# A change to a kernel

A Trainium2 kernel in raw Bass. Each change is traced through the code before it is run; then its result is given, and at the end why.

## The inputs

From the reference program:

~~~python
D_MODEL = 1024
BATCH = 1
SEQ = 512
DEPTH = 2
CHUNK = 64
Q_BLOCK = 128
HEAD_DIM = 64
N_HEADS_TOTAL = D_MODEL // HEAD_DIM
N_HEADS_B = N_HEADS_TOTAL // 4
N_HEADS_A = (N_HEADS_TOTAL - N_HEADS_B) // 2
N_HEADS_C = N_HEADS_TOTAL - N_HEADS_A - N_HEADS_B
DIFF_QK_DIM = HEAD_DIM // 2
DIFF_V_DIM = HEAD_DIM
WIDTH_A = N_HEADS_A * HEAD_DIM
WIDTH_B = N_HEADS_B * DIFF_V_DIM
WIDTH_C = N_HEADS_C * HEAD_DIM
B_QK_WIDTH = N_HEADS_B * 2 * DIFF_QK_DIM
D_MIX = WIDTH_A + WIDTH_B + WIDTH_C
IN_COLS = 3 * WIDTH_A + 2 * B_QK_WIDTH + WIDTH_B + 3 * WIDTH_C
LEFT_CHUNKS = 8
BAND = (LEFT_CHUNKS + 1) * CHUNK
REL_CLIP = 128
D_FF = 2816
NORM_EPS = 1e-6
NEG_INF = -1e30
FFN_RESIDUAL_WEIGHT = 0.5
N_META = 16
GROUP_HEAD_DIM = 64
D_MIX_2 = D_MODEL
ATTN_HEADS = 8
ATTN_HEAD_DIM = 64
D_ATTN = ATTN_HEADS * ATTN_HEAD_DIM
D_CONV = D_MIX_2 // 4
D_SC = D_MIX_2 - D_ATTN - D_CONV
CONV_KERNEL = 31
SC_KERNEL = 3
FFN_KERNEL = 3
RMS_EPS = 1e-6
LN_EPS = 1e-5
D_IN = sum(IN_SPLITS)
def setup_inputs(seed=0):
    out = dict(first_inputs(seed))
    for name, value in second_inputs(seed + 1).items():
        if name != "x":
            out[name + "_2"] = value
    return out
def setup_inputs(seed=0):
    import zlib
    import numpy as np
    out = dict(_drawn_inputs(seed))
    spreads = {}
    factors = {'diff_lambda_q1': 2.984,
     'diff_lambda_k1': 7.104,
     'a_dw_b_2': 4.28,
     'a_ln_g_2': 2.871,
     'a_ln_b_2': 8.0}
    for name, (base, spread) in spreads.items():
        noise = np.random.default_rng([zlib.crc32(name.encode()), seed]).standard_normal(out[name].shape)
        drawn = base * np.exp(spread * noise) if base else spread * noise
        out[name] = __import__('jax').numpy.asarray(drawn.astype(out[name].dtype))
    for name, factor in factors.items():
        out[name] = (out[name] * factor).astype(out[name].dtype)
    return out
~~~

## The kernel

This version passes the check below. Parts that the changes do not touch are left out, as marked.

~~~python
import math
from contextlib import ExitStack
import concourse.bass as bass
from concourse import mybir
F32 = mybir.dt.float32
F32R = mybir.dt.float32r
ALU = mybir.AluOpType
ACT = mybir.ActivationFunctionType
AX = mybir.AxisListType
P = 128
D = 1024
KD = D // P
FF = 2816
KF = FF // P
SEQ = 512
META = 16
LEAD = 4
LAYERS = 2
PAIR = 2 * P
# ... lines 20 to 31 left out
KINDS = "AAABBCCC"
# ... lines 33 to 37 left out
UNITS1 = 32
# ... lines 39 to 60 left out
QB = 5
# ... lines 62 to 103 left out
def schedule1():
    n = UNITS1
    steps = [Step() for s in range(n + LAG1 + 1)]
    for s, st in enumerate(steps):
        st.pv = []
# ... lines 109 to 114 left out
        if s > LAG1:
            st.pv = [s - LAG1 - 1]
            if st.pv[0] % 4 == 3:
                st.pairs = [st.pv[0] // 4]
# ... lines 119 to 126 left out
    for st in steps:
        st.parts = [st.tiles[0:2], st.tiles[2:4], st.tiles[4:]]
        st.done_in = [[g for g, t in part if t == 7] for part in st.parts]
        st.done = [g for part in st.done_in for g in part]
# ... lines 131 to 134 left out
    for st in steps:
# ... lines 136 to 143 left out
TEV1 = t_events1(STEPS1)
# ... lines 145 to 159 left out
def schedule2():
    steps = [Step() for s in range(UNITS2 + 3)]
    items = [("h", g, hf, t) for g in range(8, PW2) for hf in range(2) for t in range(8)]
    for s, st in enumerate(steps):
        st.sc = s if s < UNITS2 else None
        st.tr = s - 2 if 2 <= s < UNITS2 + 2 else None
        st.pv = s - 3 if s >= 3 else None
        st.vt = s // QB if s % QB == 1 and s < UNITS2 else None
        st.sums = SUMS_STEP.get(s, (None, None, None))
# ... lines 169 to 171 left out
        st.parts = [tiles[:a], tiles[a:c], tiles[c:]]
        st.pw = False
# ... lines 174 to 181 left out
    for st in steps:
        parts = [i for part in st.parts for i in part]
        st.halves = [(i[1], i[2]) for i in parts if i[0] == "h" and i[3] == 7]
        st.done = [g for g, hf in st.halves if hf == 1] + ([PW2] if ("w", 1, 1) in parts else [])
# ... lines 186 to 188 left out
    for st in steps:
# ... lines 190 to 197 left out
    return sum(k is not None for st in STEPS2[:step] for k in st.sums)
# ... lines 199 to 230 left out
def program(nc, I, out):
    with ExitStack() as ctx:
# ... lines 233 to 236 left out
        TM = SEQ + META
# ... lines 238 to 248 left out
        SS = sb("S", [P, 6, TM + META])
        S = [SS[:, i, :] for i in range(6)]
        r = sb("r", [P, TM])
        par = sb("par", [P, PAR_COLS])
        ident = sb("ident", [P, P])
# ... lines 254 to 267 left out
        tbias_dram = nc.dram_tensor("tbias_scratch", (LAYERS * 6, P, SEQ), F32).ap()
        rev_dram = nc.dram_tensor("rev_scratch", (LAYERS * 6, 640), F32).ap()
        ps = ctx.enter_context(nc.psum_tensor("ps", [P, 8, 512], F32))
# ... lines 271 to 285 left out
        m1 = Record()
        m1.ohi = ab("m1_ohi", [P, KD, SEQ], F32R)
        m1.olo = ab("m1_olo", [P, KD, SEQ], F32R)
        m1.q = [ab(f"m1_q{i}", [P, SEQ]) for i in range(2)]
        m1.k = [ab(f"m1_k{i}", [P, SEQ]) for i in range(2)]
        m1.vt = [ab(f"m1_vt{i}", [P, SEQ]) for i in range(2)]
        m1.v = [ab(f"m1_v{i}", [P, 4, P]) for i in range(2)]
        m1.w = [ab(f"m1_w{i}", [P, 4, SEQ]) for i in range(3)]
        m1.scan = ab("m1_scan", [P, 2, SEQ + 1])
        m1.pt = [ab(f"m1_pt{i}", [P, 2, 4, P]) for i in range(2)]
        m1.slope = ab("m1_slope", [P, 4, P], F32R)
        m1.nmax = [ab(f"m1_nmax{i}", [P, 4]) for i in range(3)]
        m1.sums = [ab(f"m1_sums{i}", [P, 4]) for i in range(3)]
        m1.inv = [ab(f"m1_inv{i}", [P, 4]) for i in range(3)]
        m1.c1 = [ab(f"m1_c1{i}", [P, 2]) for i in range(3)]
        m1.nlam = ab("m1_nlam", [P, 1])
        tb = y[:, :, :].rearrange("p k t -> p (k t)")[:, 0:6 * SEQ].rearrange("p (h c) -> p h c", h=6)
        m1.ob, m1.sqb, m1.rb = tb[:, 0:2, :], tb[:, 2:4, :], tb[:, 4:6, :]
# ... lines 304 to 323 left out
        m2.pt = [ab(f"m2_pt{i}", [P, 2, 4, P]) for i in range(2)]
# ... lines 325 to 375 left out
        def semaphores(b):
# ... lines 377 to 389 left out
            s.scores_free = sem(f"{b}_scores_free")
# ... lines 391 to 468 left out
        s_rev, s_revd, s_tbias, s_mask = sem("s_rev"), sem("s_revd"), sem("s_tbias"), sem("s_mask")
# ... lines 470 to 474 left out
        CR = 2
# ... lines 476 to 493 left out
        def gain(col, l, c):
            return par[:, bass.ds(l * KD + (col + c), 1)]
        def load_raw(sp, b, g, slot, src, shape):
# ... lines 497 to 499 left out
            sp.dma_start(dst, src.rearrange("(k p) c -> p k c", p=P)).then_inc(b.s.weights_landed[slot], 16)
        def split_hi(act, b, g, g2, slot, n=1024, into=None):
# ... lines 502 to 505 left out
            act.activation(into[:, 0:n], raw[slot][:, 0:n], ACT.Copy).then_inc(b.s.weights_hi, 1)
# ... lines 507 to 515 left out
        def tile_mm(pe, b, bank, slot, wcol, hi, lo, first, last):
            wh, wl = (whi[slot], wlo[slot]) if isinstance(slot, int) else slot
            wh, wl = wh[:, wcol:wcol + P], wl[:, wcol:wcol + P]
            for n, (t0, w) in enumerate(halves(b)):
                o = ps[:, bank + n, 0:w]
                pe.matmul(o, wh, hi[:, t0:t0 + w], start=first, stop=False)
# ... lines 522 to 556 left out
        def part_mm(pe, o, wh, wl, hi, lo, first, last):
            pe.matmul(o, wh, hi, start=first, stop=False)
# ... lines 559 to 580 left out
        def pe_first(pe, b, g, gb, tiles):
            def view(bank, h, apart=False):
                t0, w = IN[g][h]
                return ps[:, bank, t0:t0 + w] if b.nh == 1 and not apart else ps[:, bank + h, 0:w]
# ... lines 585 to 624 left out
        def act_norm(act, idx, bank, dst, bias=None):
            act.wait_ge(e.norm_sums, idx)
            src, log = (ps[:, bank, 0:dst.shape[1]], dst) if isinstance(bank, int) else (
                bank, dst.rearrange("p (a t) -> p a t", a=2))
            act.activation(log, src, ACT.Ln, bias=eps[:, :] if bias is None else bias,
# ... lines 630 to 636 left out
        def act_pre_norm(act, g, h):
            t0, w = IN[g][h]
            act_norm(act, pre(g, h), sum_bank(g, f"pre {h}") if KIND[g][1] == "1" else spare(g, h), r[:, t0:t0 + w])
            if KIND[g] == "F1":
                act.activation(ye[:, t0:t0 + w], ps[:, sum_bank(g, f"pre {h}"), 0:w], ACT.Copy,
                               bias=EPS * EPS * D / P, scale=EPS / P).then_inc(e.eps_made, 1)
        def act_x_hi(act, g, col, h, p):
# ... lines 644 to 646 left out
            for c in (2 * p, 2 * p + 1):
                ins = act.activation(xhi[:, c, t0:t0 + w], x[:, c, c0:c0 + w], ACT.Copy, scale=gain(col, LAYER[g], c))
# ... lines 649 to 672 left out
        def pool_y(pool, b, g):
            def add(dst, src):
                pool.tensor_tensor(dst, dst, src, ALU.add).then_inc(e.y_summed, 1)
# ... lines 676 to 696 left out
        def act_yevac(act, b, g, m, post_col):
# ... lines 698 to 704 left out
            for o in range(2):
                c = 2 * m + o
                ins = act.activation(tview(b, y[:, c, OFF[g]:OFF[g] + b.T]), pview(b, obank(g, m, o)), ACT.Copy,
                                     scale=gain(post_col, LAYER[g], c))
            ins.then_inc(e.out_free, 1)
        def act_ypart(act, b, g, gb, nq, m, h, post_col):
# ... lines 711 to 720 left out
            b0, step = obank(g, m, 0) + h, obank(g, m, 1) - obank(g, m, 0)
            for o in range(2):
                ins = act.activation(sq[o][:, t0:t0 + w], ps[:, b0 + o * step, 0:w], ACT.Square)
            ins.then_inc(e.y_squared, 1)
            for o in range(2):
                c = 2 * m + o
                ins = act.activation(y[:, c, y0:y0 + w], ps[:, b0 + o * step, 0:w], ACT.Copy,
# ... lines 728 to 771 left out
            sp.dma_start(xin[:, 0:2, :], tokens[:, 0:2, :]).then_inc(s_ld[1], 16)
            load_raw(sp, b, f.gb(0), 0, up_rows(0, 0), (4, PAIR))
            load_raw(sp, b, f.gb(0) + 1, 1, up_rows(0, 1), (4, PAIR))
            sp.dma_start(raw2[:, :].rearrange("p (k c) -> p k c", k=4),
                         up_rows(0, 2).rearrange("(k p) c -> p k c", p=P)).then_inc(s_raw2, 16)
            sp_params(sp)
            sp.dma_start(relin[:, :], I["rel_bias"].rearrange("l h r -> (l h) r")).then_inc(s_ld[3], 16)
            for i, n_ in enumerate(["diff_lambda_q1", "diff_lambda_k1", "diff_lambda_q2", "diff_lambda_k2"]):
                sp.dma_start(lam_in[:, i, :, :].rearrange("p l d -> p (l d)"),
                             I[n_].rearrange("l d -> (l d)").partition_broadcast(P)).then_inc(s_ld[4], 16)
            load_raw(sp, b, f.gb(0) + 3, 1, up_rows(0, 3), (4, PAIR))
            with nc.allow_non_contiguous_dma(reason="sixteen forget biases"):
                sp.dma_start(bf[:, :], I["b_forget_2"].rearrange("l h -> h l")).then_inc(s_ld[5], 16)
        def sp_ffn(sp, b, l, f, first=False):
            def up_rows(i, q):
                W = f.gate if q < 2 else f.up
                return W[bass.ds(l * D + (q % 2) * 512, 512), bass.ds(i * PAIR + f.upoff * (q // 2), PAIR)]
            if first:
                sp_first(sp, b, f, up_rows)
                for q in range(4):
                    load_raw(sp, b, f.gb(l) + 4 + q, q % 2, up_rows(1, q), (4, PAIR))
                sp.wait_ge(s_rev, 2)
                sp.dma_start(rev_dram, rev[:, :]).then_inc(s_revd, 16)
            with sp.Fori(2 if first else 0, UP_ITERS) as i:
                for q in range(4):
# ... lines 797 to 809 stand in the diff
            first = q % 2 == 0
            if first:
                pe.wait_ge(b.s.hidden_free, f.ev(l) + 2 * i + q // 2 + 1)
            apart = isinstance(i, int) and i == 0 and not b.conv
            for o in range(2):
                if o == 1 and between is not None:
                    between()
                for kk in range(4):
                    k = 4 * (q % 2) + kk
                    bank, wcol = 4 * (q // 2) + 2 * o, kk * PAIR + o * P
                    if apart:
                        for h, (t0, w) in enumerate(IN[0]):
                            ins = part_mm(pe, ps[:, bank + h, 0:w], whi[q % 2][:, wcol:wcol + P],
                                          wlo[q % 2][:, wcol:wcol + P], xhi[:, k, t0:t0 + w], xlo[:, k, t0:t0 + w],
                                          False, kk == 3)
                        continue
                    ins = tile_mm(pe, b, bank, q % 2, wcol,
                                  xhi[:, k, :], xlo[:, k, :], first and kk == 0, not first and kk == 3)
            ins.then_inc(b.s.granules_done, 1)
        def pe_strassen(pe, b, l, f, i, q, count):
            n = f.hb(l) // KF
            pe.wait_ge(b.s.weights_split, f.gb(l) + 4 * i + q + 1 + CR)
            pe.wait_ge(b.s.sums_split, STRASSEN_GRAN * n + count)
            pe.wait_ge(b.s.t_lo, 4 * n + 4)
# ... lines 834 to 836 left out
            b0, s2 = 4 * (q // 2), q % 2
# ... lines 838 to 847 left out
            for a in range(2):
                kp = 2 * (q % 2) + a
                for bank, h, first, last, wt, mv in (
# ... lines 851 to 857 left out
                    ins = part_mm(pe, ps[:, b0 + bank, h * hw:h * hw + hw], *wt, *mv,
                                  s2 == 0 and a == 0 and first, s2 == 1 and a == 1 and last)
# ... lines 860 to 938 left out
        def act_ffn(act, b, g, f):
# ... lines 940 to 943 left out
            def first_tap(i, up):
                for o in range(2):
                    act.wait_ge(b.s.up_in, 2 * f.hb(l) + 4 * i + 2 * up + o + 1)
                    act.activation(S[2 + 2 * up + o][:, 0:b.T], S[o][:, 2:2 + b.T], ACT.Copy,
                                   scale=tap(l, 2, 2 * i + o, up)).then_inc(b.s.last_tap, 1)
            n = f.hb(l) // KF
            def sums_hi(count, q):
                act.wait_ge(b.s.sums_made, STRASSEN_GRAN * n + count)
                act.activation(sumhi[q % 2][:, :], wsum[:, :], ACT.Copy).then_inc(b.s.sums_hi, 1)
            def hidden_hi(k):
                act.wait_ge(b.s.hidden_done, f.hb(l) + k + 1)
                act.activation(hhi[:, k, 0:b.T], hf[:, k, 0:b.T], ACT.Copy,
                               scale=-1.0 if k >= 2 * FIRST and k % 2 == 0 else 1.0).then_inc(b.s.hidden_hi, 1)
            def blocks_hi(i, q, count):
                act.wait_ge(b.s.weights_landed[q % 2], 16 * (f.gb2(l) + 2 * i + q // 2) + 16)
                act.wait_ge(b.s.granules_done, gb + 4 * i + q + 1)
                act.activation(blocks(whi[q % 2]), blocks(raw[q % 2]), ACT.Copy).then_inc(b.s.weights_hi, 1)
                sums_hi(count, q)
            def corner(i):
                act.wait_ge(b.s.granules_done, gb + 4 * i + 4 + CR)
                act.wait_ge(b.s.hidden_free, f.ev(l) + 2 * i + 1 + CR)
                act.activation(S[0][:, SEQ // 2:SEQ], ps[:, 4, 0:SEQ // 2], ACT.Copy).then_inc(b.s.corner_out, 1)
            def x_scaled():
                for c in range(KD):
                    ins = act.activation(xg[:, c, :], x[:, c, OFF[g]:OFF[g] + SEQ], ACT.Copy,
                                         scale=gain(PRE[KIND_AT[g]], l, c))
                ins.then_inc(b.s.x_scaled, 1)
            def t_hi(*cs):
                for c in cs:
                    j = T_ORDER[c]
                    act.wait_ge(b.s.t_made, 4 * n + c + 1)
                    act.activation(thi[:, j, :, :], tsum[:, j, :, :], ACT.Copy).then_inc(b.s.t_hi, 1)
# ... lines 976 to 981 left out
            def hidden(i):
# ... lines 983 to 985 left out
                for o in range(2):
                    act.wait_ge(b.s.hidden_done, f.hb(l) + 2 * i + o + 1)
                    act.activation(hhi[:, bass.ds(2 * i + o, 1), 0:b.T].rearrange("p a t -> p (a t)"),
                                   S[4 + o][:, 0:b.T], ACT.Copy).then_inc(b.s.hidden_hi, 1)
# ... lines 990 to 1039 left out
        def out_hi(act, b, g, gb, gb2, qs, j):
# ... lines 1041 to 1051 left out
            elif m == late and q == 0:
                act.wait_ge(b.s.pv_done, (LAYER[g] + 1) * (UNITS1 if b.n == 1 else UNITS2))
            split_hi(act, b, gb + j, gb2 + j // 2, j % 2, n, into)
        def act_out(act, b, g, gb, gb2, qs, first=2):
# ... lines 1056 to 1065 left out
            for j in range(nq * late):
                if j == nq:
                    act.preload_act_table_set("natural_log_exp_and_others")
                if first <= j + 2 < nq * late + 2 * (KIND[g][0] == "F"):
# ... lines 1070 to 1125 left out
        def dve_ffn(dve, b, g, f, ch):
# ... lines 1127 to 1148 left out
            def combine(count):
                hw = SEQ // 2
                b0, d = 4, 4
                def both(bank):
                    return ps[:, b0 + bank, :].rearrange("p (a t) -> p a t", a=2)
# ... lines 1154 to 1165 left out
                ch(dve.tensor_tensor(S[d][:, hw:SEQ], ps[:, b0 + 2, hw:SEQ], u[:, 0, :], ALU.add))
# ... lines 1167 to 1234 left out
            def hidden(i):
                dve.wait_ge(b.s.silu_done, f.hb(l) + 2 * i + 2)
                dve.tensor_tensor(hf[:, bass.ds(2 * i, 2), 0:SEQ], SS[:, 4:6, 0:SEQ], SS[:, 2:4, 0:SEQ],
# ... lines 1238 to 1252 left out
            def own_lo(i):
                for o in range(2):
                    dve.wait_ge(b.s.hidden_hi, f.hb(l) + 2 * i + o + 1)
                    h = bass.ds(2 * i + o, 1)
# ... lines 1257 to 1336 left out
        def dve_out(dve, b, g, gb, qs, ch, first=2):
            nq = len(qs)
            for j in range(first, DOWN_PAIRS * nq):
# ... lines 1340 to 1352 left out
        def act_first(act):
# ... lines 1354 to 1363 left out
            act.activation(whi[2][:, :], raw2[:, :], ACT.Copy).then_inc(b1.s.weights_hi, 1)
# ... lines 1365 to 1367 left out
                for p in range(4):
                    act_x_square(act, 0, h, p)
        def tap(l, k, chunk, up):
            return par[:, bass.ds(l * 132 + chunk + (PAR_FCW + 44 * k + 22 * up), 1)]
        def ffn1(which):
            g0 = 0 if which == 0 else FFN_GRAN + MIX1_GRAN
            return Ffn(
                gb=lambda l: l * b1.GL + g0,
                gb2=lambda l: l * (b1.GL // 2) + g0 // 2,
                ev=lambda l: l * b1.evf_layer + 2 * UP_ITERS * which, hb=lambda l: l * 2 * KF + KF * which,
                gate=I[f"ffn{which + 1}_w_gate"].rearrange("l d f -> (l d) f"),
                up=I[f"ffn{which + 1}_w_up"].rearrange("l d f -> (l d) f"), upoff=0,
                down=I[f"ffn{which + 1}_w_down"].rearrange("l f d -> (l f) d"))
        f1, f2 = ffn1(0), ffn1(1)
        mgb = lambda l: l * b1.GL + FFN_GRAN
        mgb2 = lambda l: l * (b1.GL // 2) + FFN_GRAN // 2
        win1 = I["w_in"].rearrange("l d f -> (l d) f")
        wout1 = I["w_out"].rearrange("l d f -> (l d) f")
        def sp_mix1(sp, l):
            b = b1
            for p in range(8):
                for j in range(3):
                    g = 3 * p + j
                    src = win1[bass.ds(l * D, D), QKV1[p][j]:QKV1[p][j] + P]
# ... lines 1392 to 1398 stand in the diff
                                         s_tb[h // 2], 16)
            sp_wout(sp, b, l, mgb(l) + 24, wout1)
        def sp_wout(sp, b, l, gb, W):
            for m in range(DOWN_PAIRS):
                for q in range(2):
                    src = W[bass.ds(l * D + q * 512, 512), m * PAIR:(m + 1) * PAIR]
                    load_raw(sp, b, gb + 2 * m + q, q, src, (4, PAIR))
        def gbank1(g):
            return g if g < 4 else g % 2
        def sbank(u, h, m):
            return 4 + 2 * h + m if KINDS[u // 4] == "B" else 4 + 2 * (u % 2) + h
# ... lines 1410 to 1415 stand in the diff
            U = l * UNITS1
            TE = l * len(TEV1)
            def gtile(g, t):
                if t == 0:
                    pe.wait_ge(s.weights_split, mgb(l) + g + 1 + CR)
                    if g > 3:
                        pe.wait_ge(s.columns_out, l * 24 + g + 1)
                ins = tile_mm(pe, b, gbank1(g), g % 2, t * P, xhi[:, t, :], xlo[:, t, :], t == 0, t == 7)
                if t == 7:
                    ins.then_inc(s.granules_done, 1)
            def otile(g, t):
                q = g - 24
                o, kk = (t // 4, t % 4) if q == 0 else (t % 2, t // 2)
                if t == 0:
                    pe.wait_ge(s.weights_split, mgb(l) + g + 1 + CR)
                if q == 0 and kk == 0:
                    pe.wait_ge(s.columns_out, l * 24 + 23 + o + CR)
                k = 4 * q + kk
                if o == 0 or q == 0:
                    pe.wait_ge(s.o_hi_out, l * 8 + k + 2)
                    pe.wait_ge(s.o_lo_out, l * 8 + k + 2)
                    if KINDS[k] == "B":
                        pe.wait_ge(s.b_lo, l + 1)
                ins = tile_mm(pe, b, obank(sub, 0, o), g % 2, kk * PAIR + o * P, m1.ohi[:, k, :], m1.olo[:, k, :],
                              k == 0, k == 7)
                if t == 7:
                    ins.then_inc(s.granules_done, 1)
            def fill(tiles):
                for g, t in tiles:
                    (gtile if g < 24 else otile)(g, t)
            def scores(u):
# ... lines 1447 to 1452 stand in the diff
                    for m in range(maps):
                        a = 64 * h + rows * m
                        ins = pe.matmul(ps[:, sbank(u, h, m), 0:n], m1.q[p % 2][a:a + rows, P * j:P * j + P],
                                        m1.k[p % 2][a:a + rows, 0:n], start=True, stop=(maps == 1))
                if kind == "B":
                    pe.wait_ge(s.slopes, l + 1)
                    for h in range(2):
                        for m in range(2):
                            ins = pe.matmul(ps[:, sbank(u, h, m), 0:n], m1.slope[:, 2 * (p - 3) + h, :],
                                            distr[:, SEQ - n:SEQ], start=False, stop=True)
                ins.then_inc(s.scores_done, 1)
            def vtrans(p):
                e = TEV1["v", p]
                pe.wait_ge(s.columns_out, l * 24 + 3 * p + 3 + CR)
                pe.wait_ge(s.transposed_out, TE + e + 1)
                for t in range(4):
                    ins = pe.transpose(ps[:, 2, P * t:P * t + P], m1.vt[p % 2][:, P * t:P * t + P], ident[:, :])
                ins.then_inc(s.transposed, 1)
            def ptrans(u, h):
# ... lines 1472 to 1480 stand in the diff
                pe.wait_ge(s.transposed_out, TE + TEV1["p", u, 1] + 2)
                if u == 0:
                    pe.wait_ge(s.columns_out, l * 24 + 4 + CR)
                if j == 0:
                    pe.wait_ge(s.o_hi_out, l * 8 + p + 1)
                    pe.wait_ge(s.o_lo_out, l * 8 + p + 1)
                for t in range(j + 1):
                    for h in range(2):
                        ins = pe.matmul(ps[64 * h:64 * h + 64, 3, P * j:P * j + P],
                                        m1.v[p % 2][:, t, 64 * h:64 * h + 64], m1.pt[u % 2][:, h, t, :],
                                        start=(t == 0), stop=(t == j))
                ins.then_inc(s.pv_done, 1)
            def norm_sums(c):
                pe.wait_ge(s.b_act_steps, l * 2 + 1)
                pe.wait_ge(s.transposed_out, TE + TEV1["x", c] + 1)
                ins = pe.matmul(ps[:, 2, :], bd[:, :], m1.sqb[:, c, :], start=True, stop=True)
                ins.then_inc(s.transposed, 1)
            if l == 0:
                pe_constants(pe)
            pe_first(pe, b, sub, mgb(l), [[(gbank1(g), t * P, t, t == 0, t == 7) for t in range(8)] for g in range(3)])
# ... lines 1501 to 1506 stand in the diff
                    fill(st.tiles[4:])
                if st.sc is not None:
# ... lines 1509 to 1518 stand in the diff
                    norm_sums(0)
                if st.vt is not None:
                    vtrans(st.vt)
                if st.sc != 0:
                    fill(st.parts[2])
                if st.extra is not None:
                    norm_sums(1)
            for t in range(4, 8):
                otile(25, t)
            pe_out(pe, b, sub, mgb(l) + 24, OUT_Q, m1.ohi, m1.olo, begun=1)
        def act_mix1(act, l):
            b, s = b1, b1.s
            sub = l * 3 + 1
            U = l * UNITS1
            TE = l * len(TEV1)
            def hi_split(g):
                split_hi(act, b, mgb(l) + g, mgb2(l) + g // 2, g % 2)
            hi_split(3)
            split_hi(act, b, mgb(l) + 4, mgb2(l) + 2, 0, into=whi[0])
            act_pre_norm(act, sub, 0)
            act_pre_norm(act, sub, 1)
            def outputs(p_):
                act.wait_ge(s.pv_done, U + 4 * p_ + 4)
                if KINDS[p_] == "B":
                    act.activation(m1.ob[:, p_ - 3, :], ps[:, 3, :], ACT.Copy).then_inc(s.o_hi_out, 1)
                    if p_ == 4:
                        act.wait_ge(s.o_hi_out, l * 8 + p_ + 2)
                        act.activation(m1.sqb[:, :, :], m1.ob[:, :, :], ACT.Square).then_inc(s.b_act_steps, 1)
                else:
                    act.activation(m1.ohi[:, p_, :], ps[:, 3, :], ACT.Copy).then_inc(s.o_hi_out, 1)
            def transposed(v, h):
                nn = unit1(v)[3]
# ... lines 1551 to 1558 stand in the diff
                    act.wait_ge(s.max_done, l * MAX1 + u + 1)
                    for i in range(2):
                        w = m1.w[u % 3][:, i, 0:n]
                        ins = act.activation(w, w, ACT.Exp, bias=m1.nmax[u % 3][:, i:i + 1],
                                             accum_out=m1.sums[u % 3][:, i:i + 1])
                    ins.then_inc(s.exp_done, 1)
                    return
                act.wait_ge(s.transposed, TE + TEV1["p", u - 3, 1] + 1)
                for h in range(2):
                    act.wait_ge(s.max_done, l * MAX1 + 12 + 2 * (u - 12) + h + 1)
                    for m in range(2):
                        ins = act.activation(m1.w[u % 3][:, 2 * m + h, 0:n], ps[:, sbank(u, h, m), 0:n], ACT.Exp,
                                             bias=m1.nmax[u % 3][:, 2 * h + m:2 * h + m + 1],
                                             accum_out=m1.sums[u % 3][:, 2 * m + h:2 * m + h + 1])
                ins.then_inc(s.exp_done, 1)
                act.wait_ge(s.exp_done, U + u + 1)
                act.sem_inc(s.scores_free, 1)
            def sigmoids(u):
                p, j, kind, n = unit1(u)
                w = m1.w[u % 3]
                act.wait_ge(s.scores_done, U + u + 1)
                act.wait_ge(s.transposed, TE + TEV1["p", u - 3, 1] + 1)
                S_ = ps[:, sbank(u, 0, 0):sbank(u, 0, 0) + 2, 0:n]
                act.activation(w[:, 0:2, 0:n], S_, ACT.Sigmoid)
                act.activation(w[:, 2:4, 0:n], S_, ACT.Sigmoid, scale=-1.0).then_inc(s.exp_done, 1)
                act.wait_ge(s.exp_done, U + u + 1)
                act.sem_inc(s.scores_free, 1)
            for h in range(4):
                ins = act.activation(m1.slope[:, h, :], ident[:, :], ACT.Copy, scale=-SLOPE[h])
            ins.then_inc(s.slopes, 1)
# ... lines 1589 to 1601 stand in the diff
                    outputs(p_)
                for g in st.done_in[1]:
                    if g < 24:
                        hi_split(g + 2)
                if st.vt is not None:
                    act.wait_ge(s.transposed, TE + TEV1["v", st.vt] + 1)
                    act.activation(m1.v[st.vt % 2][:, :, :].rearrange("p a b -> p (a b)"), ps[:, 2, :],
                                   ACT.Copy).then_inc(s.transposed_out, 1)
                for g in st.done_in[2]:
                    if g < 24:
                        hi_split(g + 2)
                if st.extra is not None:
                    for c in range(2):
                        act.wait_ge(s.transposed, TE + TEV1["x", c] + 1)
                        act.activation(m1.rb[:, c, :], ps[:, 2, :], ACT.Ln, bias=eps[:, :],
                                       scale=1.0 / 64).then_inc(s.transposed_out, 1)
                    act.wait_ge(s.transposed_out, TE + TEV1["x", 1] + 2)
                    act.activation(m1.rb[:, :, :], m1.rb[:, :, :], ACT.Exp, scale=-0.5).then_inc(s.b_act_steps, 1)
                if n_step == B_NORM + 2:
                    act.wait_ge(s.b_scaled, l + 1)
                    for c in range(2):
                        ins = act.activation(m1.ohi[:, 3 + c, :], m1.ob[:, c, :], ACT.Copy,
                                             scale=par[:, bass.ds(l + PAR_SUBLN, 1)])
                    ins.then_inc(s.b_hi, 1)
            act_out(act, b, sub, mgb(l) + 24, mgb2(l) + 12, OUT_Q)
        def dve_mix1(dve, l, ch):
            b, s = b1, b1.s
            sub = l * 3 + 1
            U = l * UNITS1
            TE = l * len(TEV1)
            def evac(g):
# ... lines 1633 to 1635 left out
                factor = (B_SCALE if KINDS[p] == "B" else 0.125) if j == 0 else 1.0
# ... lines 1637 to 1643 left out
            ch(dve.tensor_copy(m1.nlam[:, 0:1], nlam[:, bass.ds(l, 1)]))
            def weights(u):
                p, j, kind, n = unit1(u)
                w, inv, c1 = m1.w[u % 3], m1.inv[u % 3], m1.c1[u % 3]
                dve.wait_ge(s.exp_done, U + u + 1)
# ... lines 1649 to 1654 left out
            def probabilities(u):
# ... lines 1656 to 1658 left out
                if kind != "B":
                    dve.wait_ge(s.exp_done, U + u + 1)
# ... lines 1661 to 1666 left out
                elif kind == "B":
# ... lines 1668 to 1685 left out
            def logits(u):
# ... lines 1687 to 1693 left out
                dve.wait_ge(s.scores_done, U + u + 1)
                if kind == "A":
                    if u >= 3:
                        dve.wait_ge(s.transposed, TE + TEV1["p", u - 3, 1] + 1)
                    b0 = sbank(u, 0, 0)
                    ch(dve.tensor_tensor(w[:, 0:2, 0:n], ps[:, b0:b0 + 2, 0:n], tb[:, 2 * p:2 * p + 2, SEQ - n:SEQ],
                                         ALU.add))
                    ch.wait()
                    dve.sem_inc(s.scores_free, 1)
                    dve.tensor_reduce(nmax[:, 0:2], w[:, 0:2, 0:n], AX.X, ALU.max, negate=True).then_inc(s.max_done, 1)
                else:
                    for h in range(2):
                        b0 = sbank(u, h, 0)
                        dve.tensor_reduce(nmax[:, 2 * h:2 * h + 2], ps[:, b0:b0 + 2, 0:n], AX.X, ALU.max,
                                          negate=True).then_inc(s.max_done, 1)
            def outputs(p_):
                dve.wait_ge(s.o_hi_out, l * 8 + p_ + 2)
                if KINDS[p_] == "B":
# ... lines 1712 to 1715 left out
            for n_step, st in enumerate(STEPS1):
                last = n_step - 1 if 0 < n_step <= UNITS1 else None
                if last is not None:
                    if KINDS[last // 4] == "B":
# ... lines 1720 to 1722 left out
                if st.sc is not None and KINDS[st.sc // 4] != "C":
                    logits(st.sc)
                if last is not None and KINDS[last // 4] == "B":
# ... lines 1726 to 1738 left out
                if n_step == B_NORM + 4:
                    dve.wait_ge(s.b_scaled, l + 1)
                    dve.wait_ge(s.b_hi, l + 1)
                    dve.scalar_tensor_tensor(out=m1.olo[:, 3:5, :], in0=m1.ob[:, :, :],
                                             scalar=par[:, bass.ds(l + PAR_SUBLN, 1)],
# ... lines 1744 to 1761 left out
        def sp_mix2(sp, l):
            for g in range(OUT2):
                if g == PW2:
                    load_raw(sp, b2, g2b(l) + g, g % 2, pw2[bass.ds(l * 2 * P, 2 * P), :], (2, PAIR))
# ... lines 1766 to 1768 left out
                load_raw(sp, b2, g2b(l) + g, g % 2, win2[bass.ds(row, D), c0:c0 + P], (8, P))
            for m in range(DOWN_PAIRS):
                for j, q in enumerate(OUT2_ORDER):
                    src = wout2[bass.ds(l * D + q * 512, 512), m * PAIR:(m + 1) * PAIR]
                    load_raw(sp, b2, g2b(l) + OUT2 + 2 * m + j, j, src, (4, PAIR))
# ... lines 1774 to 1789 left out
        def pe_mix2(pe, l):
            b, s = b2, b2.s
            sub = 3 * LAYERS + 2 * l
            U = l * UNITS2
            TE = l * len(TEV2)
# ... lines 1795 to 1831 left out
            def omm(m, o, k, first, last):
                j = OUT2_ORDER.index(k // 4)
                wcol = (k % 4) * PAIR + o * P
                return tile_mm(pe, b, obank(sub, m, o), j if m == 0 else home(sub, m, j), wcol, m2.ohi[:, k, :],
                               m2.olo[:, k, :], first, last)
            def otile(o, k):
# ... lines 1838 to 1842 left out
                elif k == 0:
                    pe.wait_ge(s.exp_done, U + UNITS2)
                return omm(0, o, k, k == 0, k == 3)
            def scores(u):
# ... lines 1847 to 1850 left out
                else:
                    pe.wait_ge(s.exp_done, U + u)
# ... lines 1853 to 1871 left out
            def vtrans(p, n_step):
                e = TEV2["v", p]
                pe.wait_ge(s.columns_out, l * NCOL + QKV2[p] + 3 + CR)
                pe.wait_ge(s.transposed_out, TE + e + 1)
                pe.wait_ge(s.sums_read, XE + sums_before(n_step) + 1)
                pe.transpose(ps[0:2 * META, 7, 0:P], m2.vt16[p % 2][:, :], ident[:, :])
                for t in range(4):
                    t0 = META + P * t
                    ins = pe.transpose(ps[:, 2, P * t:P * t + P], m2.vt[p % 2][:, t0:t0 + P], ident[:, :])
# ... lines 1881 to 1883 left out
            def ptrans(u, h, n_step):
                p, qb, t0, nq, n = unit2(u)
                if h == 0:
                    pe.wait_ge(s.probs_done, U + u + 1)
                pe.wait_ge(s.transposed_out, TE + TEV2["p", u, h] + 1)
                if h == 0:
                    bank, c0 = tail_bank(qb)
                    if bank == 6:
                        pe.wait_ge(s.sums_read, XE + sums_before(n_step) + 1)
                    ins = pe.transpose(ps[0:2 * META, bank, c0:c0 + P], m2.wf[u % 3][:, 0:2 * META], ident[:, :])
                for t in range(qb):
                    ins = pe.transpose(ps[:, 2, P * t:P * t + P],
                                       m2.w[u % 3][:, h, META + P * t:META + P * t + P], ident[:, :])
                ins.then_inc(s.transposed, 1)
            def pv(u):
                p, qb, t0, nq, n = unit2(u)
                pe.wait_ge(s.transposed_out, TE + TEV2["p", u, 1 if qb else 0] + 2)
                if qb == 0:
                    pe.wait_ge(s.transposed_out, TE + TEV2["v", p] + 2)
                if qb < 2:
                    pe.wait_ge(s.o_hi_out, l * 8 + 2 * p + qb + 1)
                c0 = P * max(qb - 1, 0)
                ins = pe.matmul(ps[:, 3, c0:c0 + nq], m2.v16[p % 2][:, :], m2.pt16[u % 2][:, 0:nq],
                                start=True, stop=(qb == 0))
                for t in range(qb):
                    for h in range(2):
                        ins = pe.matmul(ps[64 * h:64 * h + 64, 3, c0:c0 + nq], m2.v[p % 2][:, t, 64 * h:64 * h + 64],
                                        m2.pt[u % 2][:, h, t, :], start=False, stop=(t == qb - 1))
                ins.then_inc(s.pv_done, 1)
            def sums(k, n_step):
# ... lines 1914 to 1923 left out
                if n_step >= UNITS2:
                    pe.wait_ge(s.exp_done, U + UNITS2)
                if n_step > UNITS2:
                    pe.wait_ge(s.transposed_out, TE + TEV2["p", UNITS2 - 1, 0] + 2)
                for bank, (t0, w) in zip((SUMS_BANK, SUMS_BANK + 1), halves(b)):
                    for j, src in enumerate(srcs):
                        ins = pe.matmul(ps[:, bank, 0:w], mat[:, 0:P], src[:, t0:t0 + w],
# ... lines 1931 to 1941 left out
            for n_step, st in enumerate(STEPS2):
                if st.tr is not None:
                    ptrans(st.tr, 0, n_step)
# ... lines 1945 to 1947 left out
                if st.pv is not None:
                    pv(st.pv)
                if st.sums[0] is not None:
                    sums(st.sums[0], n_step)
                if st.tr is not None and unit2(st.tr)[1] > 0:
                    ptrans(st.tr, 1, n_step)
# ... lines 1954 to 1966 left out
            pe.wait_ge(s.transposed_out, TE + len(TEV2) + 1)
# ... lines 1968 to 1982 left out
        def act_mix2(act, l):
            b, s = b2, b2.s
            sub = 3 * LAYERS + 2 * l
            U = l * UNITS2
            TE = l * len(TEV2)
# ... lines 1988 to 2001 left out
            for g in range(2, 8):
                if g > 2:
                    hi_split(g + 2)
                if g == 3:
                    act.wait_ge(s.forget_sums, l + 1)
                    for a in (0, 64):
                        ins = act.activation(m2.nfx[a:a + 8, :], m2.nf, ACT.Copy)
# ... lines 2009 to 2013 left out
            def transposed(v, h):
                p, qb, t0, nq, n = unit2(v)
                act.wait_ge(s.transposed, TE + TEV2["p", v, h] + 1)
                if h == 0 and v >= 2:
                    act.wait_ge(s.pv_done, U + v - 1)
                if h == 0:
                    src = ps[0:2 * META, 6, 0:P] if qb == QB - 1 else ps[0:2 * META, 2, 3 * P:4 * P]
                    ins = act.activation(m2.pt16[v % 2][:, :], src, ACT.Copy)
                if qb:
                    ins = act.activation(m2.pt[v % 2][:, h, 0:qb, :].rearrange("p a b -> p (a b)"),
                                         ps[:, 2, 0:P * qb], ACT.Copy)
                ins.then_inc(s.transposed_out, 1)
            def norm(u):
                n = unit2(u)[4]
                act.wait_ge(s.inv_done, U + u + 1)
                for h in range(2):
                    w = m2.w[u % 3][:, h, 0:n]
                    ins = act.activation(w, w, ACT.Copy, scale=m2.inv[u % 3][:, h:h + 1])
                ins.then_inc(s.probs_done, 1)
            def exps(u):
                n = unit2(u)[4]
                act.wait_ge(s.max_done, U + u + 1)
                if u >= 3:
                    v = u - 3
                    act.wait_ge(s.transposed, TE + TEV2["p", v, 1 if unit2(v)[1] else 0] + 1)
# ... lines 2039 to 2043 left out
            def outputs(v):
                p, qb, t0, nq, n = unit2(v)
                if qb in (0, QB - 1):
                    act.wait_ge(s.pv_done, U + v + 1)
                    dst, src = (y[:, p, 0:META], ps[:, 3, 0:META]) if qb == 0 else (y[:, p, META:TM], ps[:, 3, :])
                    act.activation(dst, src, ACT.Copy).then_inc(s.o_hi_out, 1)
            def square(c):
                t = head_tile(c)
                if c == 3:
                    act.wait_ge(s.head_scaled, l * 8 + 2)
                    act.wait_ge(s.pv_done, U + UNITS2)
# ... lines 2055 to 2077 left out
            def hi(c):
                act.wait_ge(s.head_scaled, l * 8 + HEADS_ORDER.index(c) + 1)
                act.activation(m2.ohi[:, c, :], y[:, c, :], ACT.Copy,
                               scale=gain(PAR_HEADG, l, c)).then_inc(s.head_hi, 1)
            def pw_out(o):
                act.wait_ge(s.granules_done if o else s.pw_done, g2b(l) + PW2 + 1 + CR if o else l + 1)
                act.activation(tview(b, y[:, 4 + o, :]), pview(b, 0), ACT.Copy).then_inc(s.pw_out, 1)
            for n_step, st in enumerate(STEPS2):
# ... lines 2086 to 2110 left out
                if st.vt is not None:
                    act.wait_ge(s.transposed, TE + TEV2["v", st.vt] + 1)
                    act.activation(m2.v16[st.vt % 2][:, :], ps[0:2 * META, 7, 0:P], ACT.Copy)
                    act.activation(m2.v[st.vt % 2][:, :, :].rearrange("p a b -> p (a b)"), ps[:, 2, :],
                                   ACT.Copy).then_inc(s.transposed_out, 1)
                if st.pv is not None:
                    if st.pv == UNITS2 - 1:
                        square(3)
                    outputs(st.pv)
# ... lines 2120 to 2126 left out
                if n_step == LN_STEP + 3:
                    act.wait_ge(s.ln_scaled, l + 1)
                    for c in range(2):
                        ins = act.activation(aconv[:, c, :], aconv[:, c, :], ACT.Silu,
                                             bias=par[:, bass.ds(l * 2 + (PAR_LNB + c), 1)],
                                             scale=par[:, bass.ds(l * 2 + (PAR_LNG + c), 1)])
                    ins.then_inc(s.ln_silu, 1)
                    act.wait_ge(s.ln_silu, 2 * l + 1)
                    act.activation(m2.ahi[:, :, :], aconv[:, :, :], ACT.Copy).then_inc(s.ln_silu, 1)
# ... lines 2136 to 2142 left out
        def dve_mix2(dve, l, ch):
            b, s = b2, b2.s
            sub = 3 * LAYERS + 2 * l
            U = l * UNITS2
            TE = l * len(TEV2)
# ... lines 2148 to 2165 left out
            def evac(g):
                dve.wait_ge(s.granules_done, g2b(l) + g + 1 + CR)
                rows = 8 if g == 0 else P
                src = ps[0:rows, gbank(g):gbank(g) + 2, 0:b.w]
# ... lines 2170 to 2173 left out
                if g in QKV2:
                    ins = dve.scalar_tensor_tensor(out=dst, in0=src, scalar=0.125, in1=rr, op0=ALU.mult, op1=ALU.mult)
                else:
                    ins = dve.tensor_tensor(dst, src, rr, ALU.mult)
# ... lines 2178 to 2195 left out
            def short_conv(c, part):
# ... lines 2197 to 2199 left out
                for k in ((2,), (1,), (0,))[part]:
                    w = par[:, bass.ds(l * 6 + (PAR_SCW + 2 * k + c), 1)]
# ... lines 2202 to 2211 left out
            def depthwise(n):
                for t, c in DW_OPS[dw_at[0]:dw_at[0] + n]:
                    w = par[:, bass.ds(l * 2 * TAPS + (PAR_DW + 2 * t + c), 1)]
                    src, dst = apad[:, c, t:t + TM], aconv[:, c, :]
                    if t == 0:
                        dve.tensor_scalar(dst, src, w, par[:, bass.ds(l * 2 + (PAR_DWB + c), 1)], ALU.mult,
                                          ALU.add).then_inc(s.dw_taps, 1)
                    else:
                        dve.wait_ge(s.dw_taps, l * len(DW_OPS) + 2 * (t - 1) + c + 1)
                        dve.scalar_tensor_tensor(out=dst, in0=src, scalar=w, in1=dst, op0=ALU.mult,
# ... lines 2222 to 2233 left out
            dve.tensor_scalar(m2.u, m2.u, bf[:, bass.ds(l, 1)], None, ALU.add).then_inc(s.forget_in, 1)
# ... lines 2235 to 2259 left out
            def largest(u):
                n = unit2(u)[4]
                dve.wait_ge(s.scores_done, U + u + 1)
# ... lines 2263 to 2273 left out
            for n_step, st in enumerate(STEPS2):
                if 0 < n_step <= UNITS2:
                    u = n_step - 1
                    dve.wait_ge(s.exp_done, U + u + 1)
# ... lines 2278 to 2373 left out
        def pool_masks(pool):
            pool.memset(ident[:, :], 0.0).then_inc(s_mask, 1)
            pool.wait_ge(s_mask, 1)
            pool.affine_select(out=ident[:, :], in_=ident[:, :], compare_op=ALU.not_equal, fill=1.0, base=0,
# ... lines 2378 to 2391 left out
        def dve_setup(dve, ch):
# ... lines 2393 to 2396 left out
            for b in (b1, b2):
                dve.sem_inc(b.s.hidden_free, CR)
                dve.sem_inc(b.s.columns_out, CR)
                dve.sem_inc(b.s.scores_free, CR)
# ... lines 2401 to 2462 left out
        def act_constants(act):
            act.wait_ge(s_const, 1)
            act.activation(identr[:, :], ident[:, :], ACT.Copy).then_inc(s_round, 1)
            for i in range(4):
                a = 32 * i
                act.activation(sel[a:a + 32, :], ident[a:a + 32, a:a + 8], ACT.Copy).then_inc(s_round, 1)
# ... lines 2469 to 2471 left out
            act.activation(negr[:, :], negc[:, :], ACT.Copy).then_inc(s_round, 1)
            act.activation(distr[:, :], dist[:, :], ACT.Copy).then_inc(s_round, 1)
        def pe_setup(pe):
# ... lines 2475 to 2477 left out
            for h, ld in enumerate((s_ld[1], s_ld[6])):
                if h == 1:
                    pe.wait_ge(s_ld[0], 16 * 6)
                    pe.transpose(ps[:, 7, 0:PSIZE[0]], prow[0][0:PSIZE[0], :],
                                 ident[0:PSIZE[0], 0:PSIZE[0]]).then_inc(s_pt, 1)
                pe.wait_ge(ld, 16)
                for c in range(KD):
                    if h == 1 and c == 6:
                        pe.wait_ge(s_pc, 1)
                    for a in range(2):
                        t0 = P * (2 * (c % 2) + a)
                        ins = pe.transpose(ps[:, 4 * h + c // 2, t0:t0 + P], xin[:, 2 * h + a, P * c:P * c + P],
                                           ident[:, :])
                    if c % 2:
                        ins.then_inc(s_xt, 1)
        def pe_params(pe):
            pe.wait_ge(s_ld[2], 16 * NLD_PAR)
            pe.wait_ge(e.x_new, 2)
            for c in range(KD):
                ins = pe.transpose(ps[:, 1, META * c:META * c + META], metain[:, P * c:P * c + P],
                                   ident[0:META, 0:META])
            ins.then_inc(s_xt, 1)
            pe.wait_ge(e.x_new, 4)
            for i in range(1, 6):
                n_ = PSIZE[i]
                c0 = PCOL[i] - PSIZE[0]
                pe.transpose(ps[:, 3, c0:c0 + n_], prow[i][0:n_, :], ident[0:n_, 0:n_]).then_inc(s_pt, 1)
# ... lines 2505 to 2510 left out
        def _(sp):
            for l in range(LAYERS):
                sp_ffn(sp, b1, l, f1, first=(l == 0))
# ... lines 2514 to 2540 left out
        def _(act):
# ... lines 2542 to 2550 left out
            for a in range(4):
                for h in range(2 if a < 2 else 1):
                    act.wait_ge(s_ot, 2 * a + h + 1)
                    act.activation(xout[:, a, 512 * h:512 * h + 512], ps[:, 2 * a + h, :], ACT.Copy).then_inc(s_oh, 1)
# ... lines 2555 to 2569 left out
        def _(pe):
# ... lines 2571 to 2580 left out
            for a in range(4):
                for h in range(2):
                    for c in range(4):
# ... lines 2584 to 2587 left out
                        ins = pe.transpose(ps[:, 2 * a + h, P * c:P * c + P], x[:, 4 * h + c, t0:t0 + P], ident[:, :])
# ... lines 2589 to 2610 left out
~~~

## The check

Each version is built for the chip and then run in the instruction-level simulator with its race detector on. The run must end, and the outputs must be finite and agree with the reference within bounds. A version can fail by a data race, a semaphore race, a deadlock, NaN or inf, wrong values, a read of memory that it has not written, or a refusal by the build. The simulator fills memory that was never written with NaN and refuses most reads of bytes that still belong to an earlier tile.

## Change 1, to the kernel above

~~~diff
--- before.py
+++ after.py
@@ -797,13 +797,14 @@
                     load_raw(sp, b, f.gb(l) + 4 * i + q, q % 2, up_rows(i, q), (4, PAIR))
             if first:
                 sp.wait_ge(s_revd, 16)
-                b0 = rev_dram[0:1, P - 1:P]
-                src = bass.AP(tensor=b0.tensor, offset=b0.offset, ap=[[640, 12], [-1, P], [1, SEQ]])
-                sp.dma_start(tbias_dram, src).then_inc(s_tbias, 16)
             for m in range(DOWN_PAIRS):
                 for q, k in enumerate(DOWN_Q):
                     src = f.down[bass.ds(l * FF + q * 512, k * P), m * PAIR:(m + 1) * PAIR]
                     load_raw(sp, b, f.gb(l) + UP_GRAN + 6 * m + q, q % 2, src, (k, PAIR))
+                    if first and m == 1:
+                        b0 = rev_dram[2 * q:2 * q + 1, P - 1:P]
+                        src = bass.AP(tensor=b0.tensor, offset=b0.offset, ap=[[640, 2], [-1, P], [1, SEQ]])
+                        sp.dma_start(tbias_dram[2 * q:2 * q + 2, :, :], src).then_inc(s_tbias, 16)
         def pe_up_granule(pe, b, l, f, i, q, between=None):
             g = f.gb(l) + 4 * i + q
             pe.wait_ge(b.s.weights_split, g + 1 + CR)
@@ -1392,7 +1393,7 @@
                     load_raw(sp, b, mgb(l) + g, g % 2, src, (8, P))
                 if p == 1:
                     sp.wait_ge(e.norm_sums, pre(3 * l + 1, 1))
-                    sp.wait_ge(s_tbias, 16)
+                    sp.wait_ge(s_tbias, 6 * 16)
                     for h in (0, 2, 4):
                         sp.dma_start(tb[:, h:h + 2, :],
                                      tbias_dram[l * 6 + h:l * 6 + h + 2, :, :].rearrange("h p c -> p h c")).then_inc(
@@ -1410,6 +1411,10 @@
         def unit1(u):
             p, j = divmod(u, 4)
             return p, j, KINDS[p], P * (j + 1)
+        def apart(u):
+            return all(KINDS[v // 4] != "B" for v in (u + 1, u + 2) if v < UNITS1)
+        def tbank(u, h):
+            return 4 + 2 * ((u + 1) % 2) if h == 1 and apart(u) else 2
         def pe_mix1(pe, l):
             b, s = b1, b1.s
             sub = l * 3 + 1
@@ -1447,6 +1452,8 @@
                 p, j, kind, n = unit1(u)
                 pe.wait_ge(s.columns_out, l * 24 + 3 * p + 2 + CR)
                 pe.wait_ge(s.scores_free, U + u + (2 if "B" in KINDS[p] + KINDS[max(u - 1, 0) // 4] else 1))
+                if u >= 3 and apart(u - 3):
+                    pe.wait_ge(s.transposed_out, TE + TEV1["p", u - 3, 1] + 2)
                 maps = 2 if kind == "B" else 1
                 rows = 64 // maps
                 for h in range(2):
@@ -1472,9 +1479,13 @@
                 p, j, kind, n = unit1(u)
                 if h == 0:
                     pe.wait_ge(s.probs_done, U + u + 1)
-                pe.wait_ge(s.transposed_out, TE + TEV1["p", u, h] + 1)
+                if h == 1 and apart(u):
+                    pe.wait_ge(s.scores_free, U + min(u + 2, UNITS1) + 1)
+                else:
+                    pe.wait_ge(s.transposed_out, TE + TEV1["p", u, h] + 1)
                 for t in range(j + 1):
-                    ins = pe.transpose(ps[:, 2, P * t:P * t + P], m1.w[u % 3][:, h, P * t:P * t + P], ident[:, :])
+                    ins = pe.transpose(ps[:, tbank(u, h), P * t:P * t + P], m1.w[u % 3][:, h, P * t:P * t + P],
+                                       ident[:, :])
                 ins.then_inc(s.transposed, 1)
             def pv(u):
                 p, j, kind, n = unit1(u)
@@ -1501,6 +1512,10 @@
             for st in STEPS1:
                 for u in st.tr:
                     ptrans(u, 0)
+                    if apart(u):
+                        ptrans(u, 1)
+                for u in st.pv:
+                    pv(u)
                 if st.sc == 0:
                     fill(st.tiles[:4])
                     pe_pre_sum(pe, sub, 1)
@@ -1509,10 +1524,9 @@
                     scores(st.sc)
                 if st.sc != 0:
                     fill(st.parts[0])
-                for u in st.pv:
-                    pv(u)
                 for u in st.tr:
-                    ptrans(u, 1)
+                    if not apart(u):
+                        ptrans(u, 1)
                 if st.sc != 0:
                     fill(st.parts[1])
                 if st.extra is not None:
@@ -1551,8 +1565,8 @@
                 act.wait_ge(s.transposed, TE + TEV1["p", v, h] + 1)
                 if v >= 2:
                     act.wait_ge(s.pv_done, U + v - 1)
-                act.activation(m1.pt[v % 2][:, h, :, :].rearrange("p a b -> p (a b)")[:, 0:nn], ps[:, 2, 0:nn],
-                               ACT.Copy).then_inc(s.transposed_out, 1)
+                act.activation(m1.pt[v % 2][:, h, :, :].rearrange("p a b -> p (a b)")[:, 0:nn],
+                               ps[:, tbank(v, h), 0:nn], ACT.Copy).then_inc(s.transposed_out, 1)
             def exps(u):
                 p, j, kind, n = unit1(u)
                 if kind == "A":
@@ -1589,13 +1603,16 @@
             for n_step, st in enumerate(STEPS1):
                 for v in st.tr:
                     transposed(v, 0)
+                    if apart(v):
+                        transposed(v, 1)
                 for g in st.done_in[0]:
                     if g < 24:
                         hi_split(g + 2)
                 if st.sc is not None and KINDS[st.sc // 4] == "C":
                     sigmoids(st.sc)
                 for v in st.tr:
-                    transposed(v, 1)
+                    if not apart(v):
+                        transposed(v, 1)
                 if st.sc is not None and KINDS[st.sc // 4] != "C":
                     exps(st.sc)
                 for p_ in st.pairs:
~~~

### Trace

1. The hunks in order.
 - `sp_ffn`: the single `tbias_dram` copy becomes one copy per `q` at `m == 1`, over two rows each (`rev_dram`, `tbias_dram`, `s_tbias`).
 - `sp_mix1`: the `s_tbias` wait becomes 96.
 - New `apart(u)` and `tbank(u, h)`.
 - `scores`: an added `transposed_out` wait for unit u-3.
 - `ptrans`: for h == 1 and `apart(u)`, the `transposed_out` wait becomes a `scores_free` wait, and the output goes to `tbank`.
 - PE loop: `ptrans(u, 1)` of apart units and `pv` move ahead of `scores`.
 - ACT: `transposed` reads `tbank`, and its h=1 copy, for apart units, moves ahead of `sigmoids`.

2. Bias copies. `load_raw` uses granule `6 * m + q`, and FF = 2816 is five blocks of 512 and one of 256, so q runs 0..5. Six copies cover rows 0..11, two each. The source of q=5 starts at row 10, column 127; its offsets run from 127-127 = 0 to 127+511 = 638, inside the 640-wide row. The totals are 6*16 = 96, and the wait asks for all 96. The Trainium skill (DMA: Bandwidth & Descriptors) warns that intermediate counts of a shared semaphore do not identify a finished copy; the full total does. `sp.wait_ge(s_revd, 16)` still stands before the loop. DOWN_PAIRS covers 1024/256 = 4, so m == 1 is reached, and only for l == 0. The hunk closes.

3. `apart`. KINDS gives units 0..11 A, 12..19 B, 20..31 C. False for u = 10..18; true for 0..9 and 19..31. The local names `apart` in `view` and `pe_up_granule` are local bindings and do not clash.

4. Event order. The relative order p0, p1, then norm sums and `vtrans` on `s.transposed` stays as it was on PE; ACT likewise keeps p0 before p1. The indices of TEV1 therefore keep their meaning as far as the printed loops show; `t_events1` itself is left out.

5. Does moving `pv` ahead make a cycle? `pv(u)` waits `transposed_out` for its own h=1 copy, done by ACT in the preceding step; `step s` has `st.pv = [s - LAG1 - 1]`. ACT's `transposed(v, 1)` waits on `ptrans(v, 1)` and on `pv_done` of unit v-2, both earlier on PE. The `o_hi_out` wait at j == 0 needs `outputs` of the previous pair, whose last `pv` was a step before. The `columns_out` wait for u == 0 needs granule 3; the tile schedule is left out, so that one stays unresolved. No cycle appears in printed lines.

6. Bank chosen. `sbank` for A and C is `4 + 2 * (u % 2) + h`; `tbank(u, 1)` is `4 + 2 * ((u + 1) % 2)`.
 - u=0: bank 6. Unit 1 scores sit in banks 6 and 7; unit 2 in 4 and 5.
 - u=5: bank 4. Unit 6 scores sit in 4 and 5.
 - u=31: bank 4. Unit 30 used 4 and 5; unit 32 does not exist.
 So `ptrans(u, 1)` overwrites the h=0 score bank of unit u+1. Transposes must lag by at least two units for exactly three `w` slots to make sense (`exps` of u reuses the slot of u-3), and `pv` is at s-LAG1-1, with `tr` one earlier. With LAG1 = 2, PE issues `scores(u + 1)` in step u+1 and `ptrans(u, 1)` at the head of step u+2.

7. Next writer of that bank: `scores(u + 3)`. The added line `if u >= 3 and apart(u - 3)` waits for `TEV1["p", u - 3, 1] + 2`, meaning that copy is out. For u=3: bank 6, wait on unit 0's h=1 copy. Closed for the write after. B units 12..19 use banks 4..7; units 10..18 are not apart, and unit 9's copy is waited for at `scores(12)`. Closed.

8. Previous reader of that bank: are unit u+1's scores consumed first? The line is `pe.wait_ge(s.scores_free, U + min(u + 2, UNITS1) + 1)`. The setup does `dve.sem_inc(b.s.scores_free, CR)` with CR = 2, and each unit adds one: A through `dve.sem_inc(s.scores_free, 1)`, B and C through `act.sem_inc(s.scores_free, 1)`. The base of 2 is confirmed by `scores`: a B unit uses all four banks, needs u units consumed and waits U+u+2; a non-B unit needs u-1 and waits U+u+1.
 - u=0, l=0: wait for 3, so one unit consumed, unit 0. Bank 6 belongs to unit 1, which would need 4.
 - u=5: wait for 8, so six consumed, units 0..5. Unit 6 would need 9.
 - u=30: wait for 33, so 31 consumed, units 0..30; unit 31 in bank 6 would need 34.
 - u=31: wait for 33, 31 consumed; unit 30 is in the bank and is covered.
 The wait falls one unit short for every uncapped apart unit followed by a score unit.

9. Does another line give the order? `ptrans(u, 0)` waits `probs_done` U+u+1. On DVE, in the iteration with `last = n_step - 1`, the B/non-B choice for `last` stands before `logits(st.sc)`; the non-B branch sits in lines 1720 to 1722, left out, but the later `last` block printed is for B alone. So probabilities of u appear to precede `logits(u + 1)` on DVE, and `probs_done` does not imply that the read of `ps[:, b0:b0 + 2, 0:n]` is over. The `transposed_out` wait of `ptrans(u, 0)` covers only events up to unit u-1's h=1 copy, which ACT, where unit u-1 is apart too, issues ahead of `exps(u + 1)` or `sigmoids(u + 1)`. `pv` is queued later. None names unit u+1's reader.

10. At u=0, `probs_done` 1 releases PE to one transpose into bank 2 and one straight into bank 6, while DVE proceeds to unit 1's `tensor_tensor` read of banks 6 and 7. For C units the same holds with ACT's two `Sigmoid` reads. The Trainium skill (PSUM) says that two engines on one bank and quadrant at once raise a collision, and that nothing arbitrates; even without overlap in time the scores could be overwritten first.

11. Remaining checks. PE transposes fp32 to a bank of 512 columns with at most 4*128, legal; ACT reads the same `tbank(v, h)` after `transposed`, so the reader agrees with the writer.

12. Weighing: the bias hunk and the bank's later reuse are closed; the wait on `scores_free` is one short, leaving a PE write and a DVE or ACT read of the same PSUM bank unordered. Wrong values might follow, but the unordered pair is what the detector would meet first. Forecast: a data race on PSUM bank 6 at unit 0 against unit 1.

Verdict before the run: it fails with a data race (chance of passing: 5 in 100).

### Result

The version failed with a data race.

~~~text
PsumBankConflict: PSUM bank conflict (core 0): DVE READ(ps) and the earlier PE WRITE(ps) both use PSUM bank 4, partitions 0-31, and nothing orders them: the earlier instruction is PE instruction #2404 and engine DVE is only synchronized with PE instructions through #2386.
Prior Instruction I-11325 :  PE Matmult wait:S[b1_scores_free]>=4 out=[dt.float32@ps_set+2048:[[4096, 128], [1, 128]]] in=[dt.float32@ident_set:[[128, 128], [1, 128]], dt.float32@m1_w1_set+512:[[2048, 128], [1, 128]]] start_tensor_calc=True stop_tensor_calc=True is_transpose=True tile_size=(128, 128) tile_position=(0, 0) 
Current Instruction I-6069 : DVE TensorTensor wait:S[b1_scores_done]>=3 out=[dt.float32@m1_w2_set:[[2048, 128], [512, 2], [1, 384]]] in=[dt.float32@ps_set+2048:[[4096, 128], [512, 2], [1, 384]], dt.float32@y_set+128:[[4224, 128], [512, 2], [1, 384]]] op=AluOpType.add  update:S[b1_dve_steps]++1
~~~

## Trying a fix

Step 8 found it. The PE `Matmult` that waits for `b1_scores_free` >= 4 is `ptrans(1, 1)` into bank 4; the DVE `TensorTensor` with `b1_scores_done` >= 3 is unit 2's read. The base is CR = 2, so unit 2 needs 5.

~~~diff
--- before.py
+++ after.py
@@ -1481,5 +1481,5 @@
                     pe.wait_ge(s.probs_done, U + u + 1)
                 if h == 1 and apart(u):
-                    pe.wait_ge(s.scores_free, U + min(u + 2, UNITS1) + 1)
+                    pe.wait_ge(s.scores_free, U + min(u + 2, UNITS1) + CR)
                 else:
                     pe.wait_ge(s.transposed_out, TE + TEV1["p", u, h] + 1)
~~~

The wait now counts unit u+1's own release, so the last read of its scores precedes the transpose; units 30 and 31 wait for 34, which all 32 units reach. The risk is a deadlock, but the message places unit 2's scores ahead of `ptrans(1, 1)` on PE, and their reader needs only earlier transposes. Left-out event numbers and the earlier `pv`, which waits on `columns_out`, could still hide a second fault; both look likely to hold. Chance of passing: 88 in 100.

The patched version passed the check.

The run confirms `+ CR` in the simulator; the patched version was not run on a chip. The patch cures the fault and gives up the overlap of that transpose, and of what PE issues behind it, with unit u+1's reader. No other printed place has the slip. The early `pv` and the bias copies passed with it, not alone. "their reader needs only earlier transposes" is false: `logits` and `sigmoids` also wait for `scores_done`.

## Why change 1 failed

The rule, from the message, is that two engines' accesses to one PSUM bank and the same partitions must be ordered. Before the change `ptrans(u, 1)` wrote bank 2 and waited on `transposed_out`, which counts that bank's readers; `scores_free` guarded only `scores`. The score bank has other readers, so the transpose needed its owner's release.

A chip would be harmed (not run): the transpose can overwrite scores that DVE has yet to read, and the Trainium skill on PSUM says colliding accesses are not arbitrated and give wrong data.

The trace in hindsight. Step 8 decided it: the base of 2 and the wait one unit short; its numbers for u = 0, 5, 30 and 31 recount correctly, though u = 1 was not among its samples. Its sentence that a non-B unit "waits U+u+1" is false for unit 20, which follows a B unit and waits U+u+2.

Step 12 is false in "bank 6 at unit 0 against unit 1": the message names bank 4, written for unit 1 and read for unit 2. Whether unit 0's pair was ordered by a left-out line, the message does not say.

Step 7 names "Next writer of that bank: `scores(u + 3)`"; for u = 29 to 31 no such unit exists in the layer, and later writers were not traced.

Steps 5 and 6 rest on a guessed place of `tr`, one step before `pv`, and step 6 also on a guessed LAG1 of 2; step 9 rests on left-out DVE lines. Step 9 also passes over the `vtrans` and norm-sum events, which share `transposed_out`: where one stands just before `ptrans(u, 0)` in TEV1, its copy is one that ACT issues after the same step's `exps` or `sigmoids`, so that wait may already cover unit u+1's reader. Its "None names unit u+1's reader" and step 10's account of u = 0 are therefore not shown for every unit. The result settles step 9's doubt for u = 1: nothing orders the pair. The patched version also settles step 5's cycle question in the simulator.

To carry over. When a write is moved into a PSUM bank that another engine reads, and a counting semaphore is to order the two, count which read the awaited value proves, including the semaphore's starting value, and compare it with the last read of that bank before the write.
